# A change to a kernel

A Trainium2 kernel in raw Bass. Each change is traced through the code before it is run; then its result is given, and at the end why.

## The inputs

From the reference program:

~~~python
D_MODEL = 1024
BATCH = 1
SEQ = 512
DEPTH = 2
GRID_W = 64
CTX_LEN = 256
HEAD_DIM = 128
A_Q_HEADS = 4
A_KV_HEADS = 2
B_Q_HEADS = 4
B_KV_HEADS = 2
A_GROUP = A_Q_HEADS // A_KV_HEADS
B_GROUP = B_Q_HEADS // B_KV_HEADS
A_QW = A_Q_HEADS * HEAD_DIM
A_KVW = A_KV_HEADS * HEAD_DIM
B_QW = B_Q_HEADS * HEAD_DIM
B_KVW = B_KV_HEADS * HEAD_DIM
ATTN_SECTIONS = (A_QW, A_KVW, A_KVW, B_QW, B_KVW, B_KVW)
ATTN_IN = A_QW + 2 * A_KVW + B_QW + 2 * B_KVW
ATTN_MIX = A_QW + B_QW
ATTN_SCALE = HEAD_DIM ** -0.5
Q_BLOCK = 128
WINDOW = 128
ROPE_THETA = 10000.0
ROPE_AXIS_DIM = HEAD_DIM // 2
GLA_HEADS = 4
GLA_KEY_DIM = D_MODEL // 2
GLA_VAL_DIM = D_MODEL
GLA_DK = GLA_KEY_DIM // GLA_HEADS
GLA_DV = GLA_VAL_DIM // GLA_HEADS
GLA_IN = 2 * GLA_KEY_DIM + 2 * GLA_VAL_DIM
GLA_GATE_RANK = 16
GLA_GATE_NORM = 16.0
GLA_CHUNK = 64
D_FF = 2816
CONV_W = 3
N_ATTN_LAYERS = (DEPTH + 1) // 2
N_GLA_LAYERS = DEPTH // 2
DEEPNORM_ALPHA = (2 * DEPTH) ** 0.25
EPS = 1e-6
def setup_inputs(seed: int = 0) -> dict:
    key = jax.random.key(seed)
    ks = jax.random.split(key, 23)
    def nrm(k, shape, scale):
        return jax.random.normal(k, shape, jnp.float32) * scale
    d, f = D_MODEL, D_FF
    na, ng = N_ATTN_LAYERS, N_GLA_LAYERS
    return {
        'x': nrm(ks[0], (BATCH, SEQ, d), 1.0),
        'c': nrm(ks[1], (BATCH, d), 1.0),
        'ctx': nrm(ks[2], (BATCH, CTX_LEN, d), 1.0),
        'c_ctx': nrm(ks[3], (d,), 1.0),
        'ada_w': nrm(ks[4], (DEPTH, d, 6 * d), 0.5 * d ** -0.5),
        'ada_b': nrm(ks[5], (DEPTH, 6 * d), 0.01),
        'ln_g': 1.0 + nrm(ks[6], (DEPTH, 2, d), 0.02),
        'ln_b': nrm(ks[7], (DEPTH, 2, d), 0.02),
        'ffn_w_up': nrm(ks[8], (DEPTH, d, 2 * f), d ** -0.5),
        'ffn_conv_w': nrm(ks[9], (DEPTH, CONV_W, 2 * f), CONV_W ** -0.5),
        'ffn_conv_b': nrm(ks[10], (DEPTH, 2 * f), 0.01),
        'ffn_w_down': nrm(ks[11], (DEPTH, f, d), DEEPNORM_BETA * f ** -0.5),
        'attn_w_in': nrm(ks[12], (na, d, ATTN_IN), d ** -0.5),
        'attn_q_norm': 1.0 + nrm(ks[13], (na, HEAD_DIM), 0.02),
        'attn_k_norm': 1.0 + nrm(ks[14], (na, HEAD_DIM), 0.02),
        'attn_sink': nrm(ks[15], (na, B_Q_HEADS), 0.5),
        'attn_w_out': nrm(ks[16], (na, ATTN_MIX, d), DEEPNORM_BETA * ATTN_MIX ** -0.5),
        'gla_w_in': nrm(ks[17], (ng, d, GLA_IN), d ** -0.5),
        'gla_w_a1': nrm(ks[18], (ng, 2, d, GLA_GATE_RANK), d ** -0.5),
        'gla_w_a2': nrm(ks[19], (ng, 2, GLA_GATE_RANK, GLA_KEY_DIM), GLA_GATE_RANK ** -0.5),
        'gla_b_a': 1.0 + nrm(ks[20], (ng, 2, GLA_KEY_DIM), 0.5),
        'gla_head_norm': 1.0 + nrm(ks[21], (ng, GLA_DV), 0.02),
        'gla_w_out': nrm(ks[22], (ng, GLA_VAL_DIM, d), DEEPNORM_BETA * GLA_VAL_DIM ** -0.5),
    }
def setup_inputs(seed=0):
    import zlib
    import numpy as np
    out = dict(_drawn_inputs(seed))
    spreads = {}
    factors = {'ctx': 4.134,
     'c_ctx': 3.07,
     'ada_b': 8.0,
     'ffn_conv_b': 25.443,
     'attn_q_norm': 8.0,
     'attn_k_norm': 8.0,
     'attn_sink': 64.0,
     'gla_w_a1': 3.751,
     'gla_w_a2': 3.864,
     'gla_b_a': 3.005,
     'gla_head_norm': 46.752}
    for name, (base, spread) in spreads.items():
        noise = np.random.default_rng([zlib.crc32(name.encode()), seed]).standard_normal(out[name].shape)
        drawn = base * np.exp(spread * noise) if base else spread * noise
        out[name] = jnp.asarray(drawn.astype(out[name].dtype))
    for name, factor in factors.items():
        out[name] = (out[name] * factor).astype(out[name].dtype)
    return out
~~~

## The kernel

This version passes the check below. Parts that the changes do not touch are left out, as marked.

~~~python
from contextlib import ExitStack, nullcontext
import concourse.bass as bass
from concourse import mybir
FP32 = mybir.dt.float32
FP32R = mybir.dt.float32r
ALU = mybir.AluOpType
ACT = mybir.ActivationFunctionType
AX = mybir.AxisListType
P = 128
D_MODEL = 1024
KT = D_MODEL // P
LAT = 512
CTX = 256
TOK = LAT + CTX
# ... lines 15 to 18 left out
N_KV = 2
D_FF = 2816
FT = D_FF // P
FF_GROUPS = (8, 8, 6)
# ... lines 23 to 28 stand in the diff
ALPHA = 4 ** 0.25
EPS = 1e-6
ROPE_THETA = 10000.0
MASKED = -1e30
# ... lines 33 to 38 left out
N_FFN = 2 * FT + KT * len(FF_GROUPS)
S_GLA = S_FFN0 + N_FFN
S_GLA_Q = S_GLA + 1 + GLA_HEADS
# ... lines 42 to 62 left out
class Order:
    def __init__(self, engine, sem):
        self.engine, self.sem, self.n, self.extra = engine, sem, 0, 0
    def mark(self, instruction):
        instruction.then_inc(self.sem, 1)
        self.n += 1
        return self.n + self.extra
    def wait(self, value=None):
        self.engine.wait_ge(self.sem, self.n + self.extra if value is None else value)
# ... lines 72 to 76 left out
def trunk(nc, x_in, vec_in, rep_in, slabs_in, gates_in, first_in, ada_in, rope_in, band_in, eye_in, a2_in, level_in, out):
    ctx = ExitStack()
    with ctx:
        top = [(nc.sbuf_base + 31) // 32 * 32]
        def place(name, shape, dtype=FP32, at=None):
# ... lines 82 to 100 left out
        ada_at = top[0]
# ... lines 102 to 107 left out
        cond_rep_at = top[0]
# ... lines 109 to 122 left out
        def scratch(at, *shapes, dtype=FP32):
            got = []
            for name, shape in shapes:
                size = 4
                for n in shape:
                    size *= n
                got.append(nc.alloc_sbuf_tensor_at(name, [P, *shape], dtype, offset=at))
                at += (size + 31) // 32 * 32
            assert at <= nc.sbuf_usable_end, (shapes, at, nc.sbuf_usable_end)
            return got, at
        [qkv], _ = scratch(hid_at, ("qkv", [S_ATTN_V, TOK]))
        [rope, square_a, rope_c, rope_s, junk_a, band], _ = scratch(
            free_at, ("rope", [2, LAT]), ("square_a", [3, TOK]), ("rope_c", [2, LAT]), ("rope_s", [2, LAT]),
            ("junk_a", [KT * P]), ("band", [3 * P]))
        [v_tok, row, head_r, probs, probs_t], _ = scratch(
            free_at, ("v_tok", [TOK // P, 4 * P]), ("row", [8, 8]), ("head_r", [6, TOK // P]), ("probs", [2, TOK]),
            ("probs_t", [2, TOK]))
        [junk_o], _ = scratch(free_at + 4 * 4 * TOK, ("junk_o", [KT * P]))
        [sum1, sum2, tmp, acc_g, acc_v, hid_f, sq_t], _ = scratch(
            free_at, ("sum1", [TOK]), ("sum2", [TOK]), ("tmp", [2, TOK]), ("acc_g", [TOK]), ("acc_v", [TOK]),
            ("hid_f", [TOK]), ("sq_t", [2, TOK]))
# ... lines 144 to 154 stand in the diff
        assert q_in_end <= cond_rep_at + 8 * KT * P
        [o_buf, fold1, fold2], _ = scratch(gla_at, ("o_buf", [2, LAT]), ("fold1", [2, LAT // 2]), ("fold2", [2, LAT // 4]))
        fold0 = nc.alloc_sbuf_tensor_at("fold0", [P, 2, LAT], FP32, offset=raw_at + 3 * 4 * KT * P)
        k_tok = nc.alloc_sbuf_tensor_at("k_tok", [P, 5, P], FP32, offset=raw_at)
# ... lines 159 to 162 left out
        [level_f], _ = scratch(gla_at, ("level_f", [GLA_LEVELS, P]))
        [chunk_sum, decay], _ = scratch(sums_at, ("chunk_sum", [2, GLA_HEADS, 6]), ("decay", [2, GLA_HEADS, 6]))
        [o_hi2], at = scratch(x_at, ("o_hi2", [KT, LAT]), dtype=FP32R)
        [pairs, o_g], at = scratch(at, ("pairs", [2, LAT]), ("o_g", [2, LAT]))
        assert at <= x_at + 4 * KT * TOK
        [faded], at = scratch(x_at + 4 * KT * TOK, ("faded", [4, LAT]))
        [o_lo2], at = scratch(at, ("o_lo2", [KT, LAT]), dtype=FP32R)
        assert at <= hid_at
        [key_sides], _ = scratch(at - 2 * 4 * LAT, ("key_sides", [2, LAT]))
        x_sum = [nc.alloc_sbuf_tensor_at(f"x_sum{k}", [P, LAT], FP32, offset=w_at + 4 * KT * P * (1, 3, 0, 2)[k // 2]
                                         + 4 * LAT * (k % 2)) for k in range(KT)]
        pm = [ctx.enter_context(nc.psum_tensor(f"pm{j}", [P, 1024], FP32)) for j in range(4)]
        names = ["split_hi", "split_lo", "slab_done", "psum_free", "ada_done", "ada_taken", "rep_in", "rep_done", "rep_spread",
                 "vec_in", "const_in", "cond_done", "ones_done", "x_ready",
                 "hid_ready", "act_seq", "dve_seq", "pool_seq", "out_done", "ssq_done", "squared", "normed",
# ... lines 178 to 184 stand in the diff
                 "o_std", "o_rms", "o_scaled", "o_gated", "o_hi_done", "o_ready", "exp_sink",
                 "var_done", "std2", "less_mean", "mean_done", "rms_done", "spread", "r_done", "squared_h",
                 "x_sum", "gate_done", "gate_copied", "gate_open", "added", "sink_done", "low_v", "low_p", "ln_scaled", "stat_a", "mean_b", "stat_copied", "key_r"]
        sem = {n: ctx.enter_context(nc.semaphore(n)) for n in names}
# ... lines 189 to 206 left out
        def col(name, k=0, n=1):
            return vec[:, bass.ds(VEC[name] + k, n)]
# ... lines 209 to 218 left out
        def bank_of(src, tokens=TOK):
            return src[:, 0:LAT] if tokens == LAT else src.rearrange("p (a b) -> p a b", b=512)[:, :, 0:HALF]
        def tile_for(v, tokens=TOK):
            return v if tokens == LAT else v.rearrange("p (a b) -> p a b", b=HALF)
# ... lines 223 to 225 left out
        STATE = ((3, 0, 1, 2, 3), (0, 3, 2, 1, 0))
# ... lines 227 to 241 left out
        GATE_STEPS = {}
# ... lines 243 to 269 left out
        def growing(b, slots, right):
            m = 1 << b
            first, apart = slots
# ... lines 273 to 289 left out
        def _(sp):
            sp.dma_start(vec[:, :], vec_in).then_inc(sem["vec_in"], 16)
            sp.dma_start(cond_rep[0:1, :, :], rep_in).then_inc(sem["rep_in"], 16)
            def slab_load(s, slot):
                if not (isinstance(s, int) and s < 4):
                    sp.wait_ge(sem["split_lo"], s - 3)
                sp.dma_start(raw[slot][:, :], slabs_in[s]).then_inc(raw_in[slot], 16)
            def ada_load(n, slot, taken=None):
                sp.wait_ge(sem["ada_taken"], n - 1 if taken is None else taken)
                sp.dma_start(ada_w[slot][:, :, :].rearrange("p a b -> p (a b)"), ada_in[n]).then_inc(ada_in_sem[slot], 16)
            for m in range(KT // 2):
                for j in (2 * m + 1, 2 * m):
                    sp.dma_start(ada_w[j][:, :, :].rearrange("p a b -> p (a b)"), (first_in[m] if j % 2 == 0 else ada_in[FIRST_PAIRS[j]])).then_inc(
                        ada_first[j], 16)
                    if j % 2 == 1:
                        sp.dma_start(h_res[:, 2 * m:2 * m + 2, :], x_in[:, 2 * m:2 * m + 2, :]).then_inc(x_loaded[m], 16)
# ... lines 306 to 310 left out
            sp.dma_start(rope[:, :, :], rope_in).then_inc(sem["const_in"], 16)
# ... lines 312 to 325 left out
            sp.dma_start(eye[:, :], eye_in).then_inc(sem["const_in"], 16)
            sp.dma_start(band[:, :], band_in).then_inc(sem["const_in"], 16)
# ... lines 328 to 352 left out
            with sp.Fori(2, 12) as i:
# ... lines 354 to 356 left out
                        ada_load(2 * i + u // 2 + 19, 1 - u // 2)
            for i in range(12, 17):
                for u in range(4):
                    slab_load(4 * i + u + S_FFN0, u)
# ... lines 361 to 367 stand in the diff
            slab_load(S_GLA_OUT - 1, 0)
            def gate_load(i):
                if i < 2:
                    sp.wait_ge(sem["split_lo"], S_GLA_OUT - 3 + i)
                else:
                    sp.wait_ge(sem["gate_done"], i - 1)
                sp.dma_start(gate_raw(i)[:, :], gates_in[i]).then_inc(gate_in[i % 2], 16)
            gate_load(0)
            gate_load(1)
            sp.wait_ge(sem["ld_done"], 2 * GLA_HEADS)
            sp.dma_start(level_f[:, :, :], level_in).then_inc(sem["level_in"], 16)
            for i in range(2, KT):
                gate_load(i)
            for u in range(2):
                sp.wait_ge(sem["gate_done"], KT - 1 + u)
                slab_load(S_GLA_OUT + u, 1 + u)
            sp.wait_ge(sem["gram_done"], LEVELS * GLA_HEADS)
            slab_load(S_GLA_OUT + 2, 3)
            sp.wait_ge(sem["s_prod"], 2 * GLA_HEADS)
            sp.wait_ge(sem["q_done"], GLA_HEADS)
# ... lines 388 to 391 left out
            for n in range(KT):
                sp.wait_ge(sem["h_ready"], n + 1)
                sp.dma_start(out[:, n, :], h_res[:, n, 0:LAT]).then_inc(sem["out_done"], 16)
            sp.wait_ge(sem["out_done"], 16 * KT)
        @block.tensor
        def _(pe):
            def slab_high_first(base, u, hi, lo, tokens, tiles=KT, banks=2):
# ... lines 399 to 401 left out
                pe.wait_ge(sem["psum_free"], s + 1 - banks)
# ... lines 403 to 412 left out
            def slab(base, i, u, hi, lo, tokens, tiles=KT, ready=None, value=0, banks=2):
# ... lines 414 to 416 left out
                if not (isinstance(s, int) and s < 2):
                    pe.wait_ge(sem["psum_free"], s + 1 - banks)
# ... lines 419 to 428 left out
            def first_slabs(base, hi, lo, tokens, tiles, before=None):
                for n, (k, ready, value) in enumerate(tiles):
                    if before is not None:
                        before(n)
                    if n == 0:
                        pe.wait_ge(sem["split_lo"], base + 2)
                        if base > 0:
                            pe.wait_ge(sem["psum_free"], base)
# ... lines 437 to 448 left out
            def first_modulated(base, c, tokens):
# ... lines 450 to 452 left out
                pe.wait_ge(sem["psum_free"], base)
# ... lines 454 to 458 left out
                def low(slot, k):
# ... lines 460 to 535 left out
            for j in range(KT // 2):
                s = S_ATTN_V + j
                pe.wait_ge(sem["split_lo"], s + 1)
                for t in range(TOK // P):
                    if j == 0 and t == 2:
                        pe.wait_ge(sem["psum_free"], S_ATTN_V - 1)
                    if j == 0 and t == 4:
                        pe.wait_ge(sem["psum_free"], S_ATTN_V)
# ... lines 544 to 617 left out
            def first_down(s, tokens, tiles, hidden):
# ... lines 619 to 628 left out
                pe.wait_ge(sem["psum_free"], s - 3)
# ... lines 630 to 633 left out
                pe.wait_ge(sem["psum_free"], s - 2)
# ... lines 635 to 656 left out
                    s += KT
            ffn(S_FFN0, 0, TOK)
            stats(1)
            def logits(j):
# ... lines 661 to 673 stand in the diff
                if n == 1:
                    slab_high_first(S_GLA, n + 1, x_hi, x_lo, TOK)
                elif n > 1:
                    slab(S_GLA, 0, n + 1, x_hi, x_lo, TOK if n < GLA_HEADS else LAT)
# ... lines 678 to 680 left out
            def value_slab(g, j):
# ... lines 682 to 684 left out
                for t in range(TOK // P):
                    if (g, j, t) == (0, 0, 0):
                        pe.wait_ge(sem["psum_free"], S_GLA_Q)
                    if (g, j, t) == (0, 0, 2):
                        pe.wait_ge(sem["psum_free"], S_GLA_V - 1)
# ... lines 690 to 698 stand in the diff
                        k = 2 * j + kk
                        for x, w in ((x_hi, w_hi), (x_hi, w_lo), (x_lo, w_hi)):
                            last = pe.matmul(value_bank(g, t), x[:, k, t * P:(t + 1) * P], w[slot][:, 4 * P * kk:4 * P * (kk + 1)],
                                             start=(k == 0 and x is x_hi and w is w_hi), stop=(k == KT - 1 and x is x_lo))
# ... lines 703 to 766 left out
            def gate_tiles(step_):
                if step_ not in GATE_STEPS:
                    return
                i, first, end = GATE_STEPS[step_]
# ... lines 771 to 812 left out
        def _(act):
            order = Order(act, sem["act_seq"])
            def split(s, slot):
                act.wait_ge(raw_in[slot % 4], 16 * (s // 4 + 1) if isinstance(s, int) else s)
                act.activation(w_hi[slot % 2][:, :], raw[slot % 4][:, :], ACT.Copy).then_inc(sem["split_hi"], 1)
            def step(base, i, u, evacuate, first=False, ahead=True, out=None):
                s = base + u + 4 * i
                act.wait_ge(sem["slab_done"], s + 1)
                src = pm[(base + u) % 2 if out is None else out]
                if first:
                    evacuate(s, i, u, src)
                nxt = base + u + 2
                if ahead and not (isinstance(s, int) and s + 2 >= N_SLABS):
                    act.wait_ge(raw_in[nxt % 4], 16 * (nxt // 4 + 1) + 16 * i)
                    act.activation(w_hi[nxt % 2][:, :], raw[nxt % 4][:, :], ACT.Copy).then_inc(sem["split_hi"], 1)
                if not first:
                    evacuate(s, i, u, src)
            act.wait_ge(sem["vec_in"], 16)
            act.activation(cond[:, :, :].rearrange("p a b -> p (a b)"), col("cond", 0, 2 * KT), ACT.Silu).then_inc(
# ... lines 832 to 837 left out
            def modulate(n, c, tokens):
# ... lines 839 to 849 left out
                if n >= 1:
                    act.wait_ge(sem["mod_f"], KT * (c + 1) + n + 1)
                    act.activation(x_hi[:, n, 0:tokens], mod_t[:, n % 4, 0:tokens], ACT.Copy).then_inc(sem["x_hi_done"], 1)
            def high_part(n, first, tokens):
                act.wait_ge(sem["mod_f"], first + n + 1)
                act.activation(x_hi[:, n, 0:tokens], mod_t[:, n % 4, 0:tokens], ACT.Copy).then_inc(sem["x_hi_done"], 1)
# ... lines 856 to 865 left out
            def copy_qkv(s, i, u, src):
                act.activation(tile_for(qkv[:, bass.ds(s, 1), :].rearrange("p a b -> p (a b)")), bank_of(src), ACT.Copy).then_inc(sem["psum_free"], 1)
# ... lines 868 to 877 left out
            def copy_attn_value(t):
                act.activation(v_tok[:, t, :], attn_value_bank(t), ACT.Copy).then_inc(sem["v_copied"], 1)
# ... lines 880 to 886 left out
            act.sem_inc(sem["psum_free"], N_ATTN_IN - S_ATTN_V)
            def copy_turned(n):
                width = len(UNITS[n]["tiles"]) * P
                act.wait_ge(sem["turned"], n + 1)
                act.activation(probs_t[:, n % 2, 0:width], pm[n % 3][:, 0:width], ACT.Copy).then_inc(sem["turn_copied"], 1)
            def out_hi(n):
                u = UNITS[n]
                act.wait_ge(sem["pv_done"], n + 1)
                act.activation(x_hi[:, u["out"], u["q0"]:u["q0"] + P], weighed(n), ACT.Copy).then_inc(
                    sem["o_hi"], 1)
            def exponentiate(n):
# ... lines 898 to 905 left out
                if u["sink"] is not None:
                    act.activation(r[:, 3:4], col("sink", u["sink"]), ACT.Exp, bias=r[:, 1:2], scale=-1.0).then_inc(
# ... lines 908 to 920 left out
            def residual_phase(base, layer, part, tokens, norm=None, after=None):
# ... lines 922 to 924 left out
                def evacuate(s, i, u, src):
# ... lines 926 to 936 left out
                    last.then_inc(sem["psum_free"], 1)
# ... lines 938 to 953 left out
            def norm_phase(c, tokens):
                act.wait_ge(sem["var_done"], c + 1)
                n = tokens // P
                act.activation(small[:, 2, 0:n], small[:, 1, 0:n], ACT.Sqrt, bias=col("eps")).then_inc(sem["std2"], 1)
                if c == 3:
                    for n in range(KT):
                        act.wait_ge(sem["centred"], KT * c + n + 1)
                        act.activation(h_res[:, n, 0:tokens], h_res[:, n, 0:tokens], ACT.Identity, bias=col("ln_b", KT * c + n),
                                       scale=col("ln_g", KT * c + n)).then_inc(sem["h_ready"], 1)
# ... lines 963 to 968 left out
            def ffn(base, layer, tokens):
                s0 = base
                done = FT * layer
                for g, tiles in enumerate(FF_GROUPS):
                    for part in ([range(1), act.Fori(1, tiles // 2)] if g == 0 else [act.Fori(0, tiles // 2)]):
                      with nullcontext(0) if isinstance(part, range) else part as i:
                        for u in range(4):
                            def evacuate(s, i, u, src):
# ... lines 977 to 980 left out
                                act.wait_ge(sem["acc_free"], pair + 1)
# ... lines 982 to 985 left out
                                if u % 2 == 1:
                                    act.wait_ge(sem["psum_free"], s)
                                    act.activation(acc_g[:, 0:tokens], acc_g[:, 0:tokens], ACT.Silu).then_inc(
                                        sem["silu_done"], 1)
                                    act.wait_ge(sem["acc_free"], pair + 2)
                                    act.activation(hid_hi[:, bass.ds(2 * i + u // 2, 1), 0:tokens],
                                                   hid_f[:, 0:tokens].rearrange("p (a b) -> p a b", a=1), ACT.Copy).then_inc(sem["hid_split"], 1)
                            step(s0, i, u, evacuate, out=u)
                    done += tiles
                    s0 += 2 * tiles
                    residual_phase(s0, layer, G2, tokens, norm=None if g < 2 else 1 + 2 * layer,
                                   after=None if g else 2 * layer)
                    s0 += KT
# ... lines 999 to 1007 stand in the diff
                both_ways = (2 * h, 2 * h + 1)
                for j in both_ways:
                    act.wait_ge(sem["logit_done"], j + 1)
                    if j >= 2:
                        act.wait_ge(sem["ld_done"], j - 1)
                    act.activation(soft[:, j % 2, :], pm[2 + j % 2][:, 0:TOK], ACT.Abs, bias=col("b_a", j)).then_inc(
                        sem["abs_done"], 1)
                for j in both_ways:
                    act.wait_ge(sem["abs_done"], j + 1)
                    order.mark(act.activation(soft[:, j % 2, :], soft[:, j % 2, :], ACT.Exp, scale=-1.0))
                order.wait()
                for j in both_ways:
                    act.activation(soft[:, j % 2, :], soft[:, j % 2, :], ACT.Ln, bias=1.0).then_inc(sem["log_done"], 1)
            def take_query(s, i, u, src):
                act.activation(gla_q[:, u - 1 - GLA_HEADS, :], src[:, 0:LAT], ACT.Copy, scale=P ** -0.5).then_inc(sem["psum_free"], 1)
# ... lines 1023 to 1027 left out
            act.wait_ge(sem["ld_done"], 2 * GLA_HEADS)
# ... lines 1029 to 1033 left out
            act.activation(chunk_sum[:, :, :, :].rearrange("p a b c -> p (a b c)"),
                           chunk_sum[:, :, :, :].rearrange("p a b c -> p (a b c)"), ACT.Copy, scale=INV).then_inc(
# ... lines 1036 to 1040 left out
            def copy_value(g, t):
                act.activation(gla_v[:, t, 4 * P * g:4 * P * (g + 1)], value_bank(g, t), ACT.Copy).then_inc(sem["v_copied"], 1)
# ... lines 1043 to 1057 left out
            act.sem_inc(sem["psum_free"], 8)
# ... lines 1059 to 1069 left out
            def copy_keys(q):
# ... lines 1071 to 1076 left out
                act.activation(k_tok[:, 4, :], turned_key(4), ACT.Copy).then_inc(sem["k_copied"], 1)
            def set_keys(h):
# ... lines 1079 to 1082 left out
                act.activation(faded[:, 1:3, :], gla_k[:, h:h + 1, 0:LAT].to_broadcast([P, 2, LAT]), ACT.Copy).then_inc(
# ... lines 1084 to 1098 left out
            def keep_queries(h):
# ... lines 1100 to 1102 left out
                act.activation(*two_queries(True), ACT.Copy).then_inc(sem["q_kept"], 1)
            def diagonal(h):
# ... lines 1105 to 1112 left out
                act.activation(pairs[:, h % 2, :], level_bank(n), ACT.Copy, scale=2.0).then_inc(sem["level_used"], 1)
# ... lines 1114 to 1119 left out
            def output_std(h):
# ... lines 1121 to 1123 left out
                act.activation(head_std[:, :], head_bank, ACT.Sqrt, bias=col("eps"), scale=1.0 / (2 * P)).then_inc(
                    sem["o_std"], 1)
            def finish_head(h):
                for vt in range(2):
                    act.wait_ge(sem["o_scaled"], 2 * h + vt + 1)
                    act.activation(o_hi2[:, 2 * h + vt, :], o_buf[:, vt, :], ACT.Copy).then_inc(sem["o_hi_done"], 1)
            def copy_gate(step_):
                if step_ in GATE_READY:
                    i = GATE_READY[step_]
                    act.wait_ge(sem["gate_done"], i + 1)
                    act.activation(gla_g[:, i, :], gate_bank, ACT.Copy).then_inc(sem["gate_copied"], 1)
# ... lines 1135 to 1199 left out
        def _(dve):
# ... lines 1201 to 1205 left out
            def step(base, i, u, evacuate=None, first=False, ahead=True, out=None):
                s = base + u + 4 * i
                src = pm[(base + u) % 2 if out is None else out]
                if first:
                    evacuate(s, i, u, src)
                if ahead and not (isinstance(s, int) and s + 2 >= N_SLABS):
                    rest(s + 2, base + u + 2)
                if evacuate is not None and not first:
                    evacuate(s, i, u, src)
            dve.memset(mean_w[:, :], 1.0 / D_MODEL).then_inc(sem["ones_done"], 1)
            dve.memset(ones[:, :], 1.0).then_inc(sem["ones_done"], 1)
            dve.memset(acc_g[:, 0:1], 0.0).then_inc(sem["acc_free"], 1)
# ... lines 1218 to 1276 left out
                dve.wait_ge(sem["psum_free"], h + 1)
# ... lines 1278 to 1363 left out
            def residual_phase(base, tokens, scale, norm=None, beside=None, per=0, after=None):
                first = done[0]
# ... lines 1366 to 1368 left out
                def evacuate(s, i, u, src):
                    n = 4 * i + u
                    dve.wait_ge(sem["psum_free"], s + 1)
                    old = scale if after is None else scaled_ln[:, after, 0, bass.ds(n, 1)]
                    dve.scalar_tensor_tensor(tile_of(n, tokens), tile_of(n, tokens), old,
                                             tmp[:, u % 2 if not isinstance(n, int) else n % 2, 0:tokens],
                                             ALU.mult, ALU.add).then_inc(sem["residual"], 1)
                    if norm is not None and n < KT - 1:
                        dve.wait_ge(sem["residual"], first + n + 1)
                        if not (norm == 0 and n == 0):
                            dve.wait_ge(sem["added"], (KT - 1) * norm + n)
                        dve.tensor_tensor(sum1[:, 0:tokens], sum1[:, 0:tokens], tile_of(n, tokens), ALU.add).then_inc(
                            sem["added"], 1)
                if norm is not None:
                    for j in range(8):
                        step(base + j, 0, 0, lambda s, i, u, src, j=j: evacuate(s, 0, j, src),
                             first=norm is not None and j == 7)
# ... lines 1386 to 1400 left out
            def fuse(c):
# ... lines 1402 to 1411 left out
                order.wait()
                order.mark(dve.tensor_tensor(fused[:, 1, :, :], fused[:, 1, :, :],
                                             mods[:, layer, shift_:shift_ + KT, :], ALU.add))
                order.wait()
            def norm_phase(c, tokens):
# ... lines 1417 to 1422 left out
                dve.tensor_tensor(small[:, 0, 0:n], pm[0][:, 0:n], stat_a[:, 0, 0:n], ALU.add).then_inc(sem["mean_done"], 1)
                dve.wait_ge(sem["mean_done"], c + 1)
                order.mark(dve.tensor_tensor(small[:, 1, 0:n], small[:, 0, 0:n], small[:, 0, 0:n], ALU.mult))
                order.wait()
                order.mark(dve.tensor_tensor(small[:, 1, 0:n], stat_a[:, 1, 0:n], small[:, 1, 0:n], ALU.subtract))
                order.wait()
                dve.wait_ge(sem["stat_done"], c + 1)
                dve.tensor_tensor(small[:, 1, 0:n], pm[1][:, 0:n], small[:, 1, 0:n], ALU.add).then_inc(
# ... lines 1431 to 1434 left out
                for n in range(KT + 2):
                    if n < KT:
                        dve.tensor_tensor(h_res[:, n, 0:tokens], h_res[:, n, 0:tokens], spread_m(0, tokens),
                                          ALU.subtract).then_inc(sem["less_mean"], 1)
# ... lines 1439 to 1444 left out
                    if c < 3 and n - 3 in LOW_ON_VECTOR:
# ... lines 1446 to 1448 left out
                        dve.tensor_tensor(x_lo[:, k, 0:tokens], mod_t[:, k % 4, 0:tokens], x_hi[:, k, 0:tokens].bitcast(FP32),
                                          ALU.subtract).then_inc(sem["low_v"], 1)
# ... lines 1451 to 1455 left out
            def ffn(base, layer, tokens):
                s0 = base
                done = FT * layer
                for g, tiles in enumerate(FF_GROUPS):
# ... lines 1460 to 1465 left out
                    with nullcontext(0) if unrolled else dve.Fori(0, tiles // 2) as i0:
                      for i in range(tiles // 2) if unrolled else (i0,):
                        if not unrolled:
                            order.enter(i, 4 + per)
                        for u in range(4):
                            def evacuate(s, i, u, src):
# ... lines 1472 to 1484 left out
                                order.wait()
# ... lines 1486 to 1489 left out
                                last.then_inc(sem["psum_free"], 1)
                                if u % 2 == 1:
                                    dve.wait_ge(sem["psum_free"], s + 1)
                                    dve.wait_ge(sem["silu_done"], pair + 1)
                                    dve.tensor_tensor(hid_f[:, 0:tokens], acc_g[:, 0:tokens], acc_v[:, 0:tokens],
                                                      ALU.mult).then_inc(sem["acc_free"], 1)
                                    dve.wait_ge(sem["hid_split"], pair + 1)
                                    dve.tensor_tensor(hid_lo[:, bass.ds(2 * i + u // 2, 1), 0:tokens].rearrange("p a b -> p (a b)"),
                                                      hid_f[:, 0:tokens],
                                                      hid_hi[:, bass.ds(2 * i + u // 2, 1), 0:tokens].rearrange("p a b -> p (a b)").bitcast(FP32),
                                                      ALU.subtract).then_inc(sem["hid_ready"], 1)
# ... lines 1501 to 1513 left out
            order.mark(dve.memset(restart[:, :], 1.0))
            order.wait()
            order.mark(dve.memset(chunks(restart[:, :])[:, :, 0:1], 0.0))
            def decays(j):
                z, h = j // GLA_HEADS, j % GLA_HEADS
# ... lines 1519 to 1526 stand in the diff
                order.mark(dve.tensor_tensor_scan(cum[:, 1 - z, h, :], restart[:, :], clipped[:, :], 0.0, ALU.mult, ALU.add))
                order.wait()
                last = dve.tensor_copy(chunk_sum[:, z, h, :].unsqueeze(2), chunks(cum[:, 1 - z, h, :])[:, :, P - 1:P])
                if z == 1:
                    order.mark(last)
# ... lines 1532 to 1538 stand in the diff
                    decays(n)
                    decays(n + 1)
            for n in range(KT - 2):
                step(S_GLA_V, n // 4, n % 4)
            def join(k):
                dve.tensor_tensor(x_sum[k][:, :], x_hi[:, k, 0:LAT].bitcast(FP32), x_lo[:, k, 0:LAT].bitcast(FP32),
                                  ALU.add).then_inc(sem["x_sum"], 1)
            def step_raw(h):
# ... lines 1547 to 1554 left out
                dve.scalar_tensor_tensor(chunks(fold0[:, 0, :])[:, :, P - 1:P], chunk_sum[:, 1, h, 0:LAT // P].unsqueeze(2), 16.0,
                                         sums[:, 0, :, P - 1:P], ALU.mult, ALU.subtract).then_inc(sem["step_raw"], 1)
# ... lines 1557 to 1587 left out
            def fade_queries(h):
# ... lines 1589 to 1592 left out
                to, _ = two_queries(False)
                own, other = growing(GLA_LEVELS - 1, (0, 3), 0)
                dve.tensor_tensor(to, own, other, ALU.mult).then_inc(sem["q_done"], 1)
            def scan(q):
# ... lines 1597 to 1600 left out
                for j in range(5):
                    n = 5 * q + j
                    dst, src = state(z, STATE[z][j]), state_sum(j)
                    if j == 0:
                        dve.tensor_copy(dst, src).then_inc(sem["s_done"], 1)
                    else:
                        dve.wait_ge(sem["s_done"], n)
                        c = SCAN[z][j]
                        dve.scalar_tensor_tensor(dst, state(z, STATE[z][j - 1]), decay[:, z, h, c:c + 1], src,
                                                 ALU.mult, ALU.add).then_inc(sem["s_done"], 1)
# ... lines 1611 to 1627 left out
            def output_low(h):
                for vt in range(2):
                    dve.wait_ge(sem["o_hi_done"], 2 * h + vt + 1)
                    dve.tensor_tensor(o_lo2[:, 2 * h + vt, :], o_buf[:, vt, :], o_hi2[:, 2 * h + vt, :].bitcast(FP32),
                                      ALU.subtract).then_inc(sem["o_ready"], 1)
# ... lines 1633 to 1655 left out
            dve.wait_ge(sem["level_in"], 16)
            dve.tensor_copy(level[:, :, :], level_f[:, :, :]).then_inc(sem["level_done"], 1)
            dve.wait_ge(sem["level_done"], 1)
# ... lines 1659 to 1705 left out
        def _(pool):
            order = Order(pool, sem["pool_seq"])
            def low_part(c, tokens):
                for n in LOW_ON_GPSIMD:
                    pool.wait_ge(sem["x_hi_done"], KT * (c + 1) + n + 1)
                    pool.wait_ge(sem["mod_f"], KT * (c + 1) + n + 1)
                    pool.tensor_tensor(x_lo[:, n, 0:tokens], mod_t[:, n % 4, 0:tokens], x_hi[:, n, 0:tokens].bitcast(FP32),
                                       ALU.subtract).then_inc(sem["low_p"], 1)
            for s in range(N_ATTN_IN):
                if s < 6:
                    pool.wait_ge(sem["psum_free"], s + 1)
# ... lines 1717 to 1719 left out
            def sums_phase(c, tokens):
                order.mark(pool.memset(sum2[:, 0:tokens], 0.0))
                order.wait()
                for n in range(KT - 1):
# ... lines 1724 to 1726 left out
                    pool.tensor_tensor(sum2[:, 0:tokens], sum2[:, 0:tokens], sq_t[:, n % 2, 0:tokens],
                                       ALU.add).then_inc(sem["summed"], 1)
# ... lines 1729 to 1781 left out
def _slabs(attn_w_in, attn_w_out, gla_w_in, gla_w_a1, gla_w_out, ffn_w_up, ffn_w_down):
    import numpy as np
    def cut(w, n, rows=None):
        w = w[:, n * P:(n + 1) * P] if rows is None else w[rows[0] * P:rows[1] * P, n * P:(n + 1) * P]
        full = np.zeros((KT * P, P), w.dtype)
# ... lines 1787 to 1790 left out
    def ffn(layer):
        got, first = [], 0
        for tiles in FF_GROUPS:
            for j in range(first, first + tiles):
                got += [cut(ffn_w_up[layer], j), cut(ffn_w_up[layer], FT + j)]
            got += [cut(ffn_w_down[layer], n, (first, first + tiles)) for n in range(KT)]
            first += tiles
# ... lines 1798 to 1804 stand in the diff
    return np.stack(got), np.stack([cut(gla_w_in[0], n) for n in range(16, 24)])
def _columns(a):
    return a.reshape(-1, P).T
def kernel(x, c, ctx, c_ctx, ada_w, ada_b, ln_g, ln_b, ffn_w_up, ffn_conv_w, ffn_conv_b, ffn_w_down,
           attn_w_in, attn_q_norm, attn_k_norm, attn_sink, attn_w_out,
           gla_w_in, gla_w_a1, gla_w_a2, gla_b_a, gla_head_norm, gla_w_out):
    import numpy as np
    import concourse.bacc as bacc
    from concourse.bass_utils import run_bass_kernel_spmd
    arrays = _arrays(np, x, c, ctx, c_ctx, ada_w, ada_b, ln_g, ln_b, ffn_w_up, ffn_conv_w, ffn_conv_b, ffn_w_down,
                     attn_w_in, attn_q_norm, attn_k_norm, attn_sink, attn_w_out,
                     gla_w_in, gla_w_a1, gla_w_a2, gla_b_a, gla_head_norm, gla_w_out)
# ... lines 1817 to 1824 left out
def _arrays(np, x, c, ctx, c_ctx, ada_w, ada_b, ln_g, ln_b, ffn_w_up, ffn_conv_w, ffn_conv_b, ffn_w_down,
            attn_w_in, attn_q_norm, attn_k_norm, attn_sink, attn_w_out,
            gla_w_in, gla_w_a1, gla_w_a2, gla_b_a, gla_head_norm, gla_w_out):
    tokens = np.concatenate([x[0], ctx[0]], axis=0)
    cond = np.stack([_columns(c[0]), _columns(c_ctx)], axis=-1).reshape(P, 2 * KT)
    vec = np.concatenate([
        cond, _columns(ada_b), _columns(ln_g), _columns(ln_b), _columns(ffn_conv_w), _columns(ffn_conv_b),
        _columns(attn_q_norm), _columns(attn_k_norm), np.broadcast_to(attn_sink, (P, N_HEADS)),
        _columns(gla_b_a), _columns(gla_head_norm), np.full((P, 1), EPS, np.float32)], axis=1)
    ada = ada_w.reshape(2, D_MODEL, ADA_TILES // 2, 2, P).transpose(0, 2, 4, 3, 1).reshape(ADA_TILES, P, 2 * KT * P)
    first_ada = ada_w[0].reshape(KT, P, ADA_TILES // 2, 2, P).transpose(2, 1, 3, 0, 4).reshape(
        ADA_TILES // 2, P, 2 * KT * P)[0:KT // 2]
    cond_rep = np.stack([c[0], c_ctx]).reshape(1, 2, D_MODEL)
# ... lines 1838 to 1843 stand in the diff
    freq = freq.astype(np.float32)
    angle = np.concatenate([(t // GRID_W).astype(np.float32)[:, None] * freq,
                            (t % GRID_W).astype(np.float32)[:, None] * freq], axis=-1).T
    rope = np.stack([np.concatenate([np.cos(angle)] * 2), np.concatenate([np.sin(angle), -np.sin(angle)])], axis=1)
    q, k = np.arange(P)[:, None], np.arange(3 * P)[None, :] - P
    band = np.where(np.abs(k - q) <= WINDOW, 0.0, MASKED)
    first, second = np.arange(P)[:, None], np.arange(P)[None, :]
    level = []
    for b in range(GLA_LEVELS):
        m = 1 << b
        pair = (first // (2 * m) == second // (2 * m)) & (first // m != second // m)
# ... lines 1855 to 1861 left out
~~~

## The check

Each version is built for the chip and then run in the instruction-level simulator with its race detector on. The run must end, and the outputs must be finite and agree with the reference within bounds. A version can fail by a data race, a semaphore race, a deadlock, NaN or inf, wrong values, a read of memory that it has not written, or a refusal by the build. The simulator fills memory that was never written with NaN and refuses most reads of bytes that still belong to an earlier tile.

## Change 1, to the kernel above

~~~diff
--- before.py
+++ after.py
@@ -23,6 +23,7 @@
 CONV_W = 3
 GLA_HEADS = 4
 GLA_RANK = 16
+LOW_ROWS = 2 * GLA_RANK
 GLA_CHUNK = 128
 GLA_LEVELS = 7
 ATTN_SCALE = HEAD_DIM ** -0.5
@@ -144,11 +145,13 @@
         [mod_t], _ = scratch(free_at + 2 * 4 * TOK, ("mod_t", [4, TOK]))
         [junk_f], _ = scratch(free_at + 7 * 4 * TOK, ("junk_f", [KT * P]))
         [gla_v, cum], _ = scratch(hid_at, ("gla_v", [TOK // P, 8 * P]), ("cum", [2, GLA_HEADS, TOK]))
-        [a2, restart], _ = scratch(ada_at, ("a2", [2, GLA_HEADS * P]), ("restart", [TOK]))
+        [a2, restart], at = scratch(ada_at, ("a2", [2, GLA_HEADS * P]), ("restart", [TOK]))
+        [a2_parts], _ = scratch(at, ("a2_parts", [2, GLA_HEADS * P]), dtype=FP32R)
         [gla_g], _ = scratch(ada_at, ("gla_g", [KT, LAT]))
         [gla_k, gla_q], gla_at = scratch(free_at, ("gla_k", [GLA_HEADS, TOK]), ("gla_q", [GLA_HEADS, LAT]))
         [soft], _ = scratch(gla_at, ("soft", [2, TOK]))
-        [clipped, low], _ = scratch(cond_rep_at, ("clipped", [TOK]), ("low", [TOK]))
+        [clipped], at = scratch(cond_rep_at, ("clipped", [TOK]))
+        [low_parts], _ = scratch(at, ("low_parts", [TOK]), dtype=FP32R)
         [k_out], k_out_end = scratch(cond_rep_at, ("k_out", [TOK]))
         level = nc.alloc_sbuf_tensor_at("level", [P, GLA_LEVELS, P], mybir.dt.uint8, offset=k_out_end)
         [q_in], q_in_end = scratch(k_out_end + GLA_LEVELS * P, ("q_in", [2, LAT]))
@@ -178,7 +181,7 @@
                  "roped", "rope_p", "attn_value", "v_copied", "value_made", "score_done", "shift_done", "exp_done",
                  "probs_done", "turned", "turn_copied", "pv_done", "pv_copied", "o_hi", "residual", "summed",
                  "stat_done", "h_ready", "mod_f", "x_hi_done", "centred", "std_done", "lin_done", "silu_done",
-                 "acc_free", "hid_split", "a2_in", "level_in", "level_done", "low_done", "logit_done",
+                 "acc_free", "hid_split", "a2_in", "level_in", "level_done", "low_done", "low_rounded", "a2_rounded", "a2_done", "clipped", "logit_done",
                  "abs_done", "log_done", "ld_done", "step_raw", "step_exp", "folded", "k_grown", "q_grown", "k_merged", "keys_set", "q_set", "q_kept", "gram_done",
                  "level_used", "q_done", "k_diff", "k_exp", "k_done", "k_turned",
                  "k_copied", "s_prod", "s_done", "decay_done", "o_done", "o_sq", "o_ssq",
@@ -361,7 +364,7 @@
                     if u % 2 == 1 and 2 * i + u // 2 + 19 < ADA_TILES:
                         ada_load(2 * i + u // 2 + 19, 1 - u // 2)
             sp.wait_ge(sem["ada_taken"], ADA_TILES)
-            sp.dma_start(a2[0:2 * GLA_RANK, :, :], a2_in).then_inc(sem["a2_in"], 16)
+            sp.dma_start(a2[0:3 * LOW_ROWS, :, :], a2_in).then_inc(sem["a2_in"], 16)
             with sp.Fori(23, S_GLA_OUT // 4) as i:
                 for u in range(4):
                     slab_load(4 * i + u, u)
@@ -661,13 +664,13 @@
                 z, h = j // GLA_HEADS, j % GLA_HEADS
                 if j == 0:
                     pe.wait_ge(sem["low_done"], 1)
-                    pe.wait_ge(sem["a2_in"], 16)
+                    pe.wait_ge(sem["a2_done"], 1)
                     pe.wait_ge(sem["centred"], 2 * KT)
                 if j >= 2:
-                    pe.wait_ge(sem["ld_done"], j - 1)
+                    pe.wait_ge(sem["clipped"], j - 1)
                 for a, b in HALVES:
-                    last = pe.matmul(pm[2 + j % 2][:, a:b], a2[0:2 * GLA_RANK, z, h * P:(h + 1) * P],
-                                     low[0:2 * GLA_RANK, a:b], start=True, stop=True)
+                    last = pe.matmul(pm[2 + j % 2][:, a:b], a2_parts[0:3 * LOW_ROWS, z, h * P:(h + 1) * P],
+                                     low_parts[0:3 * LOW_ROWS, a:b], start=True, stop=True)
                 last.then_inc(sem["logit_done"], 1)
             first_modulated(S_GLA, 1, TOK)
             for n in range(2 * GLA_HEADS):
@@ -690,9 +693,9 @@
                     if (g, j, t) == (0, 0, 3):
                         pe.wait_ge(sem["psum_free"], S_GLA_V)
                     if (g, j, t) == (0, 0, 4):
-                        pe.wait_ge(sem["ld_done"], 2 * GLA_HEADS - 1)
+                        pe.wait_ge(sem["clipped"], 2 * GLA_HEADS - 1)
                     if (g, j, t) == (1, 0, 0):
-                        pe.wait_ge(sem["ld_done"], 2 * GLA_HEADS)
+                        pe.wait_ge(sem["clipped"], 2 * GLA_HEADS)
                     if (g, j) == (1, 0) and t >= 2:
                         pe.wait_ge(sem["v_copied"], TOK // P + (1, 4, 2, 3)[t - 2])
                     for kk in range(2):
@@ -999,9 +1002,10 @@
             ffn(S_FFN0, 0, TOK)
             norm_phase(1, TOK)
             def take_low(s, i, u, src):
-                act.activation(tile_for(low[0:2 * GLA_RANK, :]), bank_of(src[0:2 * GLA_RANK, :]), ACT.Copy).then_inc(sem["psum_free"], 1)
-                act.wait_ge(sem["psum_free"], s + 1)
-                act.sem_inc(sem["low_done"], 1)
+                act.activation(tile_for(low_parts[0:3 * LOW_ROWS, :]), bank_of(src[0:3 * LOW_ROWS, :]), ACT.Copy).then_inc(
+                    sem["low_rounded"], 1)
+            act.wait_ge(sem["a2_in"], 16)
+            act.activation(a2_parts[0:3 * LOW_ROWS, :, :], a2[0:3 * LOW_ROWS, :, :], ACT.Copy).then_inc(sem["a2_rounded"], 1)
             def take_key(s, i, u, src):
                 act.activation(tile_for(gla_k[:, u - 1, :]), bank_of(src), ACT.Copy).then_inc(sem["psum_free"], 1)
             def softplus(h):
@@ -1519,8 +1523,9 @@
                 dve.wait_ge(sem["abs_done"], j + 1)
                 if j >= 1:
                     dve.wait_ge(sem["ld_done"], j)
-                order.mark(dve.tensor_scalar(clipped[:, :], pm[2 + j % 2][:, 0:TOK], col("b_a", j), 0.0, ALU.add, ALU.min))
-                order.wait()
+                dve.tensor_scalar(clipped[:, :], pm[2 + j % 2][:, 0:TOK], col("b_a", j), 0.0, ALU.add, ALU.min).then_inc(
+                    sem["clipped"], 1)
+                dve.wait_ge(sem["clipped"], j + 1)
                 dve.wait_ge(sem["log_done"], j + 1)
                 order.mark(dve.tensor_tensor(clipped[:, :], clipped[:, :], soft[:, j % 2, :], ALU.subtract))
                 order.wait()
@@ -1532,7 +1537,18 @@
                     order.wait()
                     last = dve.tensor_tensor(cum[:, 1 - z, h, :], cum[:, 1 - z, h, :], clipped[:, :], ALU.subtract)
                 last.then_inc(sem["ld_done"], 1)
-            step(S_GLA, 0, 0)
+            dve.wait_ge(sem["a2_rounded"], 1)
+            hi_lo = slice(2 * LOW_ROWS, 3 * LOW_ROWS)
+            dve.tensor_tensor(a2_parts[hi_lo, :, :], a2[hi_lo, :, :], a2_parts[hi_lo, :, :].bitcast(FP32), ALU.subtract).then_inc(
+                sem["a2_done"], 1)
+            def lower_low(s, i, u, src):
+                rows = slice(LOW_ROWS, 2 * LOW_ROWS)
+                dve.wait_ge(sem["low_rounded"], 1)
+                dve.tensor_tensor(tile_for(low_parts[rows, :]), bank_of(src[rows, :]), tile_for(low_parts[rows, :]).bitcast(FP32),
+                                  ALU.subtract).then_inc(sem["psum_free"], 1)
+                dve.wait_ge(sem["psum_free"], s + 1)
+                dve.sem_inc(sem["low_done"], 1)
+            step(S_GLA, 0, 0, lower_low, first=True)
             for n in range(2 * GLA_HEADS):
                 step(S_GLA, 0, n + 1)
                 if n % 2 == 0:
@@ -1798,7 +1814,7 @@
         return got
     value_cols = np.concatenate([attn_w_in[0][:, n * P:(n + 1) * P] for n in ATTN_COLS[12:]], axis=1)
     got = [cut(attn_w_in[0], n) for n in ATTN_COLS[:12]] + values(value_cols) + [cut(attn_w_out[0], n) for n in range(KT)] + ffn(0)
-    rank = np.concatenate([gla_w_a1[0, 0], gla_w_a1[0, 1]], axis=1)
+    rank = np.concatenate([gla_w_a1[0, 0], gla_w_a1[0, 1]] * 3, axis=1)
     got += [cut(rank, 0)] + [cut(gla_w_in[0], n) for n in (*range(4, 8), *range(0, 4))]
     got += values(gla_w_in[0][:, 8 * P:12 * P]) + values(gla_w_in[0][:, 12 * P:16 * P])
     got += [cut(gla_w_out[0], n) for n in range(KT)] + ffn(1)
@@ -1838,6 +1854,7 @@
     a2 = np.zeros((2 * GLA_RANK, 2, GLA_HEADS * P), np.float32)
     for z in range(2):
         a2[z * GLA_RANK:(z + 1) * GLA_RANK, z] = gla_w_a2[0, z]
+    a2 = np.concatenate([a2] * 3)
     slabs, gates = _slabs(attn_w_in, attn_w_out, gla_w_in, gla_w_a1, gla_w_out, ffn_w_up, ffn_w_down)
     t = np.arange(LAT)
     freq = np.power(np.float32(ROPE_THETA), -np.arange(HEAD_DIM // 4, dtype=np.float32) * 2.0 / (HEAD_DIM // 2))
~~~

### Trace

1. Hunks in order.
 - `LOW_ROWS` = 32.
 - `a2_parts` (FP32R, [2, 512]) is added behind `restart`. `low` becomes the FP32R `low_parts`, at the same address behind `clipped`.
 - New semaphores: `low_rounded`, `a2_rounded`, `a2_done`, `clipped`.
 - The `a2` DMA writes rows 0:96.
 - `logits` waits `a2_done` and `clipped`, and contracts over 96 rows.
 - `value_slab` waits on `clipped` where it waited on `ld_done`.
 - `take_low` on ScalarE copies 96 rows and increments `low_rounded`. It no longer touches `psum_free` or `low_done`. ScalarE also rounds `a2`.
 - VectorE increments `clipped` in `decays`, forms the low part of `a2`, and gains `lower_low`, which increments `psum_free` and `low_done`.
 - On the host, `rank` and `a2` are repeated three times.

2. Space. `a2` takes 4096 bytes, `restart` 3072 and `a2_parts` 4096, so the group ends at `ada_at` + 11264. `gla_g` from the same base takes 8*512*4 = 16384, so the address range was already spanned. `low_parts` is 3072 bytes, as `low` was.

3. Does the arithmetic come out right? Rows 0:32 hold a hi and low hi. Rows 32:64 hold a hi and, after `lower_low`, low minus its rounding. Rows 64:96 hold a lo (`hi_lo` = 64:96) and low hi. The sum is hi·hi + hi·lo + lo·hi. `rank` has 6*16 = 96 columns, so PSUM rows 0:96 hold three copies of the same values. How `cut` pads is in left-out lines; it already took a narrow `rank` of 32 columns. Values agree.

4. Operand legality. `a2_parts[hi_lo]` and `a2[hi_lo]` both start at partition 64, so VectorE's two SBUF inputs share a quadrant. `lower_low` has one PSUM input and one SBUF input, both from partition 32 and 32 rows tall, with an SBUF output. The Trainium skill's PSUM page allows VectorE one PSUM tensor input, so this one is legal. Both matmul operands are FP32R tensors written as such.

5. Who writes `a2_parts` before it is read? The DMA fills `a2[0:96]`. ScalarE waits `a2_in` 16, writes 0:96 and increments `a2_rounded`. VectorE waits for that, rewrites 64:96 and increments `a2_done`. TensorE waits `a2_done` 1. Every link is a semaphore, closed.

6. Can ScalarE's new wait on `a2_in` hang? `N_FFN` = 2*22 + 8*3 = 68. With 12 + 4 + 8 slabs before it, `S_FFN0` = 24 and `S_GLA` = 92. The sync queue issues the `a2` DMA before `Fori(23, ...)`, whose first load is slab 92. ScalarE's look-ahead split of slab 92 already came before this point, at the end of the feed-forward, and it needs that later load. So the `a2` DMA was issued earlier and the wait ends.

7. `clipped` as a semaphore. Only VectorE increments it, once per j. For j = 0 VectorE waits 1, for j = 7 it waits 8, each behind its own increment. TensorE at j = 2 reuses `pm[2]` after `clipped` 1, and that instruction followed `abs_done` 1, so both readers of the bank are finished. At j = 7 it waits 6, which covers j = 5 on `pm[3]`. The `clipped` tile itself is still guarded by `dve.wait_ge(sem["ld_done"], j)`. The value slabs wait 7 and then 8, covering the last readers of `pm[2]` and `pm[3]`. This part holds.

8. Bank sharing in slab 92. `take_low` reads `pm[0]` rows 0:96, and `lower_low` reads rows 32:64 of the same bank. `dve.wait_ge(sem["low_rounded"], 1)` puts the second after the first, so they cannot collide.

9. Now `psum_free` around slab 92. Before the change ScalarE made the increment for 92 and then the one for 93, in one queue. After it:
 - VectorE: the subtraction does `.then_inc(sem["psum_free"], 1)`, then `dve.wait_ge(sem["psum_free"], s + 1)` with s + 1 = 93, then `dve.sem_inc(sem["low_done"], 1)`.
 - ScalarE: `take_low` increments only `low_rounded`. At slab 93, `take_key` waits `slab_done` 94 in `step` and increments `psum_free`.
 The count stands at 92 before both. Can ScalarE's increment come first?

10. What could hold ScalarE back? `step(S_GLA, 0, 1)` waits `slab_done` 94 and `raw_in` for slab 95, then evacuates; none of these names the VectorE subtraction. `slab_done` 94 is TensorE's second slab. The printed loop issues slab n + 1 only for n >= 1, so slab 93 belongs to `first_modulated`, ahead of any logits. The printed wait there is `psum_free` base = 92, and slab 93 targets `pm[1]`. VectorE's part of the split of 93 was made two steps earlier, before `lower_low`. The load of slab 95 needs only `split_lo` 92. So no printed line orders `take_key` of slab 93 after the subtraction.

11. Could ScalarE meet `low_done` indirectly first, through `softplus`, which waits on `logit_done`? The order of its calls stands in left-out lines 1023 to 1027. VectorE's printed loop runs `step(S_GLA, 0, n + 1)` before `decays(n)`. ScalarE's own order is not shown, and a `softplus` ahead of slab 93's step would close the gap.

12. Consequence. If `take_key` finishes first, `psum_free` becomes 93 while the subtraction is still in flight. The VectorE wait for 93 passes, `low_done` rises, and TensorE's `logits(0)` reads `low_parts[32:64]` while they are being written. Issue order does not help: the Trainium skill's PSUM page says that for a sequencer instruction, such as `dve.sem_inc`, the sequencer only waits for prior instructions to be dispatched, not to complete, and this wait was meant to show the subtraction complete. The feed-forward guards the same mix of incrementing engines with `act.wait_ge(sem["psum_free"], s)` before ScalarE's own work on an odd slab; `take_key` has no such wait.

13. Is it likely to show as wrong numbers? ScalarE has a split between `take_low` and `take_key`, while the subtraction starts as soon as `low_rounded` rises, so the usual timing gives right values. The wait at 93 can nevertheless be met by either engine's increment, and that needs no unlucky run to be an unordered pair.

14. Weighing. Arithmetic, space, legality, `clipped` and `a2_done` hold. The fault is `psum_free` with two unordered incrementers, ScalarE at slab 93 and VectorE at slab 92, under VectorE's wait for 93. The data race on `low_parts` only follows from that wait passing early, so it ranks second. The forecast is a semaphore race on `psum_free`; the remaining doubt is the unseen order of ScalarE's calls.

Verdict before the run: it fails with a semaphore race (chance of passing: 17 in 100).

### Result

The version failed with a semaphore race.

~~~text
SemaphoreRace: DVE (I-11927) waits for semaphore $103 psum_free >= 93, which can be met by DVE (I-11925) (incremented it to 93) and also by Activation (I-8705) (incremented it to 94): on hardware the wait may pass after either.
~~~

## Trying a fix

Step 14 found this. DVE's I-11925 is the subtraction in `lower_low` reaching 93; Activation's I-8705, reaching 94, is `take_key` for slab 93. Making `take_key` wait for 93 orders its increment and also protects TensorE's release of `pm[0]`, which moving only `low_done` would not.

~~~diff
--- before.py
+++ after.py
@@ -1008,4 +1008,6 @@
             act.activation(a2_parts[0:3 * LOW_ROWS, :, :], a2[0:3 * LOW_ROWS, :, :], ACT.Copy).then_inc(sem["a2_rounded"], 1)
             def take_key(s, i, u, src):
+                if u == 1:
+                    act.wait_ge(sem["psum_free"], s)
                 act.activation(tile_for(gla_k[:, u - 1, :]), bank_of(src), ACT.Copy).then_inc(sem["psum_free"], 1)
             def softplus(h):
~~~

At slab 93 ScalarE waits for 93, so its increment follows the one that VectorE's wait counted. Later ScalarE increments follow in its queue. The wait should end: `take_low` and the `a2` rounding precede it, and `lower_low` needs only those and earlier VectorE work. Counts and space stay unchanged. Left-out call orders, or a fault hidden behind this message, remain the risk; a pass is likely. Chance of passing: 87 in 100.

The patched version passed the check.

The run confirms that a wait ahead of `take_key`'s increment for slab 93 removes the race; the patched version was not run on a chip. That call stands in left-out lines, so naming it was an inference, which the pass supports. The patch cures the fault and keeps the change whole. It gives up the overlap of `take_key` with the subtraction at slab 93. The wait could also stand earlier on ScalarE, after `take_low`.

## Why change 1 failed

For a wait for at least a count, where the increments in question are each of 1, an increment that the wait did not count is safe only when it is ordered after the wait or after the increments that the wait counted. Before change 1, both increments came from ScalarE, and `take_low` waited for its own before going on.

A chip could meet this fault (not run). If ScalarE came first, `low_done` could rise with the subtraction in flight. The Trainium skill's PSUM page says that for a sequencer instruction, such as `dve.sem_inc`, the sequencer only waits for prior instructions to be dispatched, not to complete, so `logits(0)` could read unfinished rows 32:64 of `low_parts`.

The trace in hindsight. The forecast before the first run was right. Step 9 decided it by setting VectorE's increment beside `take_key`'s, and step 10 found no printed order between them. Recounted: 24 + 68 = 92, wait value 93, bank 92 % 2 = 0, as the trace has them. Steps 11, 12 and 13 rest on lines left out, as do step 3 for `cut` and step 6 for the look-ahead split of slab 92. Step 11 left ScalarE's call order open; the message settles that nothing ordered the two increments. Step 12's "the same mix of incrementing engines" is a guess, since the printed lines of the up-projection loops in `ffn` show only VectorE incrementing `psum_free`. Step 13's "ScalarE has a split between" depends on unprinted `step` calls; the run did have VectorE first. The second fault that step 14 names, the race on `low_parts`, was not reported in the patched version, where the early pass that would cause it is shut out.

To carry over. When a change moves one increment of a shared counting semaphore to another engine, look for every increment that a wait on the earlier count does not count, such as the next one on the old engine, and check that something orders it after that wait, or after the increments which that wait counted.
